# A change to a kernel

A Trainium2 kernel in Tile. Each change is traced through the code before it is run; then its result is given, and at the end why.

## The inputs

From the reference program:

~~~python
D_MODEL = 1024
BATCH = 1
SEQ = 512
DEPTH = 1
ROPE_THETA = 500000.0
EPS = 1e-6
Q_BLOCK = 128
D_FF = 2816
MLA_HEADS = 8
MLA_Q_RANK = 256
MLA_KV_RANK = 128
MLA_NOPE = 64
MLA_ROPE = 32
MLA_V = 64
MLA_WIDTH = MLA_HEADS * MLA_V
DIFF_HEADS = 4
DIFF_HEAD_DIM = 64
DIFF_ROT = DIFF_HEAD_DIM // 4
DIFF_WIDTH = DIFF_HEADS * 2 * DIFF_HEAD_DIM
IN_SPLITS = (MLA_Q_RANK, MLA_KV_RANK, MLA_ROPE, DIFF_WIDTH, DIFF_WIDTH, DIFF_WIDTH, D_MODEL, D_MODEL)
IN_COLS = sum(IN_SPLITS)
kernel_name = "hybrid_mla_diffattn_gated_macaron"
_first_inputs = setup_inputs
_narrow_inputs = setup_inputs
~~~

The reference program's inputs, by name, type and shape:

~~~text
x: float32 [1, 512, 1024]
positions: int32 [1, 512]
ffn1_norm: float32 [1, 1024]
ffn1_w_gate: float32 [1, 1024, 2816]
ffn1_w_up: float32 [1, 1024, 2816]
ffn1_w_down: float32 [1, 2816, 1024]
mix_norm: float32 [1, 1024]
w_in: float32 [1, 1024, 4000]
mla_q_norm: float32 [1, 256]
mla_w_uq: float32 [1, 256, 768]
mla_kv_norm: float32 [1, 128]
mla_w_ukv: float32 [1, 128, 1024]
diff_lam_q1: float32 [1, 64]
diff_lam_k1: float32 [1, 64]
diff_lam_q2: float32 [1, 64]
diff_lam_k2: float32 [1, 64]
diff_subln: float32 [1, 128]
w_proj_mla: float32 [1, 512, 1024]
w_proj_diff: float32 [1, 512, 1024]
w_out: float32 [1, 1024, 1024]
ffn2_norm: float32 [1, 1024]
ffn2_w_gate: float32 [1, 1024, 2816]
ffn2_w_up: float32 [1, 1024, 2816]
ffn2_w_down: float32 [1, 2816, 1024]
final_norm: float32 [1024]
~~~

## The kernel

This version passes the check below.

~~~python
import math
from contextlib import ExitStack
import concourse.bass as bass
import concourse.tile as tile
from concourse import mybir
from concourse._compat import with_exitstack
F32 = mybir.dt.float32
F32R = mybir.dt.float32r
I32 = mybir.dt.int32
AF = mybir.ActivationFunctionType
ALU = mybir.AluOpType
AX = mybir.AxisListType
P = 128
T = 512
NB = T // P
DM = 1024
KT = DM // P
FF = 2816
FT = FF // P
EPS = 1e-6
NH = 8
NOPE = 64
ROPE = 32
VD = 64
DH = 4
HD = 64
ROT = 16
MLA_SCALE = (NOPE + ROPE) ** -0.5
DIFF_SCALE = HD ** -0.5
LAM_INIT = 0.8 - 0.6 * math.exp(-0.3 * 0)
TWO_PI = 2.0 * math.pi
C1 = 6.28125
C2 = TWO_PI - C1
PI_LO = 3.1415925
MAGIC = 12582912.0
RSQRT_MAGIC = float(0x5F3759DF)
BIG = 1e30
BF16 = mybir.dt.bfloat16
EN = mybir.EngineType
WARM = 10
CUT = 448
MLA_LAG = 2
MLA_FILL = (2, 2, 3, 3)
DIFF_FILL = 3
def as_f32(ap):
    return ap.bitcast(F32)
@with_exitstack
def hybrid_layer_kernel(ctx: ExitStack, tc: tile.TileContext, x, positions,
                        ffn1_norm, ffn1_w_gate, ffn1_w_up, ffn1_w_down, mix_norm, w_in,
                        mla_q_norm, mla_w_uq, mla_kv_norm, mla_w_ukv,
                        diff_lam_q1, diff_lam_k1, diff_lam_q2, diff_lam_k2, diff_subln,
                        w_proj_mla, w_proj_diff, w_out,
                        ffn2_norm, ffn2_w_gate, ffn2_w_up, ffn2_w_down, final_norm,
                        rope_const, out):
    nc = tc.nc
    vec, act, pool, pe = nc.vector, nc.scalar, nc.gpsimd, nc.tensor
    const = ctx.enter_context(tc.tile_pool(name="const", bufs=1))
    small = ctx.enter_context(tc.tile_pool(name="small", bufs=4))
    wraw = ctx.enter_context(tc.tile_pool(name="wraw", bufs=2))
    wspl = ctx.enter_context(tc.tile_pool(name="wspl", bufs=3))
    psum = ctx.enter_context(tc.tile_pool(name="psum", bufs=2, space=bass.MemoryType.PSUM))
    BANKS = dict(gb=2, sc=3, tp=2, pv=1)
    def bank(tag="gb"):
        return psum.tile([P, T], F32, name="bank_" + tag, tag=tag, bufs=BANKS[tag])
    ident = const.tile([P, P], F32, name="ident")
    pool.memset(ident, 1.0)
    pool.affine_select(out=ident, in_=ident, compare_op=ALU.is_equal, fill=0.0, base=0,
                       pattern=[[-1, P]], channel_multiplier=1)
    ones = const.tile([P, 1], F32, name="ones")
    pool.memset(ones, 1.0)
    cmask = const.tile([P, T], F32, name="cmask")
    pool.memset(cmask, 0.0)
    pool.affine_select(out=cmask[:, T - P:T], in_=cmask[:, T - P:T], compare_op=ALU.is_ge, fill=-BIG,
                       base=0, pattern=[[-1, P]], channel_multiplier=1)
    def load(view, eng=None):
        _, a, b = view.shape
        t = wraw.tile([P, a, b], F32, name="raw", tag="raw")
        (eng or nc.sync).dma_start(out=t, in_=view)
        return t
    def split(src, eng=None):
        shape = list(src.shape)
        hi = wspl.tile(shape, F32R, name="whi", tag="whi")
        lo = wspl.tile(shape, F32R, name="wlo", tag="wlo")
        act.copy(hi, src)
        (eng or vec).tensor_tensor(out=lo, in0=src, in1=as_f32(hi), op=ALU.subtract)
        return hi, lo
    def kview(w, c0, c1):
        return w[0].rearrange("(a p) n -> p a n", p=P)[:, :, c0:c1]
    def mm3(ps, wh, wl, xh, xl, start, stop):
        pe.matmul(ps, wl, xh, start=start, stop=False)
        pe.matmul(ps, wh, xh, start=False, stop=False)
        pe.matmul(ps, wh, xl, start=False, stop=stop)
    def gemm(ps, whl, sel, xs):
        wh, wl = whl
        n = len(xs)
        for k, (xh, xl) in enumerate(xs):
            mm3(ps, sel(wh, k), sel(wl, k), xh, xl, k == 0, k == n - 1)
    def gemm_steps(ps, whl, sel, xs):
        wh, wl = whl
        n = len(xs)
        for k, (xh, xl) in enumerate(xs):
            mm3(ps, sel(wh, k), sel(wl, k), xh, xl, k == 0, k == n - 1)
            if k < n - 1:
                yield
    def kcols(w, k):
        return w[:, k, :]
    gain_groups = (((ffn1_norm, "ffn1", 8),),
                   ((mix_norm, "mix", 8), (ffn2_norm, "ffn2", 8), (mla_q_norm, "q", 2), (mla_kv_norm, "kv", 1),
                    (diff_subln, "sub", 1)))
    gains = {}
    def load_gains(where, group, eng):
        rows = sum(n for _, _, n in group)
        grow = where.tile([rows, P], F32, name="grow", tag=f"grow{rows}")
        r0 = 0
        for ap, name, n in group:
            eng.dma_start(out=grow[r0:r0 + n, :], in_=ap.rearrange("o (a p) -> (o a) p", p=P))
            r0 += n
        return grow
    def turn_gains(group, grow):
        rows = grow.shape[0]
        gc = const.tile([P, rows], F32, name="gc", tag=f"gc{rows}")
        ps = bank("pv")
        pe.transpose(ps[:, 0:rows], grow, ident[0:rows, 0:rows])
        vec.tensor_copy(gc, ps[:, 0:rows])
        r0 = 0
        for _, name, n in group:
            gains[name] = gc[:, r0:r0 + n]
            r0 += n
    def gain(name, k):
        return gains[name][:, k:k + 1]
    def rsqrt_cols(ssq, inv_n, n, name):
        v = small.tile([P, n], F32, name="rs_v")
        vec.tensor_scalar(out=v, in0=ssq, scalar1=inv_n, scalar2=EPS, op0=ALU.mult, op1=ALU.add)
        i = small.tile([P, n], I32, name="rs_i")
        vec.tensor_scalar(out=i, in0=v.bitcast(I32), scalar1=1, scalar2=None, op0=ALU.logical_shift_right)
        y = small.tile([P, n], F32, name=name, tag="rs_y")
        vec.tensor_scalar(out=y.bitcast(I32), in0=i, scalar1=-1.0, scalar2=RSQRT_MAGIC,
                          op0=ALU.mult, op1=ALU.add)
        h = small.tile([P, n], F32, name="rs_h")
        vec.tensor_scalar(out=h, in0=v, scalar1=-0.5, scalar2=None, op0=ALU.mult)
        for _ in range(3):
            t = small.tile([P, n], F32, name="rs_t")
            vec.tensor_tensor(out=t, in0=y, in1=y, op=ALU.mult)
            vec.tensor_tensor(out=t, in0=t, in1=h, op=ALU.mult)
            vec.scalar_tensor_tensor(out=y, in0=t, scalar=1.5, in1=y, op0=ALU.add, op1=ALU.mult)
        return y
    def bcast_cols(r):
        ps = bank("sc")
        for tb in range(NB):
            pe.matmul(ps[:, tb * P:(tb + 1) * P], r[:, tb:tb + 1].broadcast_to([P, P]), ident,
                      start=True, stop=True)
        return ps
    def ssq_cols(sq):
        ps = bank("sc")
        for tb in range(NB):
            pe.matmul(ps[:, tb:tb + 1], sq[:, tb * P:(tb + 1) * P], ones, start=True, stop=True)
        return ps[:, 0:NB]
    Rb = const.tile([P, T], F32, name="Rb")
    dram = ctx.enter_context(tc.tile_pool(name="dram", bufs=1, space=bass.MemoryType.DRAM))
    x1d = dram.tile([KT, P, T], F32, name="x1d")
    xg_stack = ExitStack()
    xgp = xg_stack.enter_context(tc.tile_pool(name="xgp", bufs=KT))
    ffn1_stack = ExitStack()
    xpool = ffn1_stack.enter_context(tc.tile_pool(name="xpool", bufs=1))
    work = ffn1_stack.enter_context(tc.tile_pool(name="work", bufs=2))
    xt = [xpool.tile([P, T], F32, name=f"xt{k}") for k in range(KT)]
    def gain_split(src, gain):
        xh = xgp.tile([P, T], F32R, name="xh", tag="xh")
        xl = xgp.tile([P, T], F32R, name="xl", tag="xl")
        act.activation(xh, src, AF.Copy, scale=gain)
        vec.scalar_tensor_tensor(out=xl, in0=src, scalar=gain, in1=as_f32(xh), op0=ALU.mult, op1=ALU.subtract)
        return xh, xl
    def set_R(r):
        ps = bcast_cols(r)
        vec.tensor_copy(Rb, ps)
    tbl = ExitStack()
    tcs = tbl.enter_context(tc.tile_pool(name="tcs", bufs=1, side="right"))
    tbl_a = ExitStack()
    tqk = tbl_a.enter_context(tc.tile_pool(name="tqk", bufs=1, side="right"))
    with tc.tile_pool(name="xnat", bufs=1) as xnp:
        xn = xnp.tile([P, NB, DM], F32, name="xn")
        xv = x[0].rearrange("(b p) d -> p b d", p=P)
        grow1 = load_gains(xnp, gain_groups[0], act)
        grow2 = load_gains(xnp, gain_groups[1], pool)
        early = []
        for c in range(4):
            cs = slice(c * 256, (c + 1) * 256)
            nc.sync.dma_start(out=xn[:, :, cs], in_=xv[:, :, cs])
            if c == 0:
                early.append(load(kview(ffn1_w_gate, 0, P)))
        early.append(load(kview(ffn1_w_up, 0, P)))
        warm = xnp.tile([P, T], BF16, name="warm")
        vec.memset(warm, 0.0)
        with tc.manual_schedule(engines={EN.PE, EN.Activation, EN.DVE}):
            ps_first = [bank(), bank()]
            first_w = [[xnp.tile([P, KT, P], F32R, name=f"first_{n}{j}") for n in ("hi", "lo")] for j in range(2)]
            xg = []
            tps = {}
            def turn(*ks):
                for k in ks:
                    ps = tps[k] = bank(("sc", "tp", "sc", "tp", "sc", "pv", "sc", "tp")[k])
                    for tb in range(NB):
                        pe.transpose(ps[:, tb * P:(tb + 1) * P], xn[:, tb, k * P:(k + 1) * P], ident)
            def first_gemm(j, *ks):
                wh, wl = first_w[j]
                for k in ks:
                    mm3(ps_first[j], wh[:, k, :], wl[:, k, :], xg[k][0], xg[k][1], k == 0, k == KT - 1)
            def split_x(*ks):
                for k in ks:
                    xg.append(gain_split(tps[k], gain("ffn1", k)))
            def split_w(j, halves=(0, 1)):
                wh, wl = first_w[j]
                for h in halves:
                    ks = slice(4 * h, 4 * h + 4)
                    act.copy(wh[:, ks, :], early[j][:, ks, :])
                    vec.tensor_tensor(out=wl[:, ks, :], in0=early[j][:, ks, :], in1=as_f32(wh[:, ks, :]),
                                      op=ALU.subtract)
            def keep_x(*ks):
                for k in ks:
                    act.copy(xt[k], tps[k])
            for _ in range(WARM):
                pe.matmul(ps_first[1], warm[:, 0:P], warm, start=True, stop=True)
            turn(0, 1)
            turn_gains(gain_groups[0], grow1)
            turn(2, 3)
            split_w(0, (0,))
            split_x(0, 1)
            split_w(0, (1,))
            first_gemm(0, 0, 1)
            split_x(2, 3)
            keep_x(0, 1)
            turn(4, 5)
            first_gemm(0, 2, 3)
            split_x(4, 5)
            keep_x(2, 3)
            split_w(1)
            turn(6, 7)
            first_gemm(0, 4, 5)
            split_x(6, 7)
            first_gemm(1, 0, 1, 2, 3)
            keep_x(4, 5, 6, 7)
            first_gemm(0, 6, 7)
            first_gemm(1, 4, 5, 6, 7)
            ssq = small.tile([P, NB], F32, name="ssq0")
            for tb in range(NB):
                junk = xnp.tile([P, DM], F32, name="junk", tag=f"junk{tb % 2}")
                if tb % 2:
                    act.activation(junk, xn[:, tb, :], AF.Square, accum_out=ssq[:, tb:tb + 1])
                else:
                    vec.tensor_tensor_reduce(out=junk, in0=xn[:, tb, :], in1=xn[:, tb, :], scale=1.0, scalar=0.0,
                                             op0=ALU.mult, op1=ALU.add, accum_out=ssq[:, tb:tb + 1])
            turn_gains(gain_groups[1], grow2)
        r0 = rsqrt_cols(ssq, 1.0 / DM, NB, "r0")
        subg = const.tile([P, 1], F32, name="subg")
        vec.tensor_scalar(out=subg, in0=gain("sub", 0), scalar1=1.0 - LAM_INIT, scalar2=None, op0=ALU.mult)
    def sumsq_add(work, acc, k, src):
        if k == 0:
            vec.tensor_tensor(out=acc, in0=src, in1=src, op=ALU.mult)
        else:
            sq = work.tile([P, T], F32, name="sq", tag="sq")
            act.activation(sq, src, AF.Square)
            vec.tensor_tensor(out=acc, in0=acc, in1=sq, op=ALU.add)
    def ffn_up(work, hp, w_gate, w_up, xg, r, first=None, extra=None):
        hs = []
        def finish(ps_g, ps_u):
            g = work.tile([P, T], F32, name="g", tag="g")
            u = work.tile([P, T], F32, name="u", tag="u")
            vec.tensor_tensor(out=g, in0=ps_g, in1=Rb, op=ALU.mult)
            act.activation(g, g, AF.Silu)
            vec.tensor_tensor(out=u, in0=ps_u, in1=Rb, op=ALU.mult)
            vec.scalar_tensor_tensor(out=g, in0=g, scalar=0.5, in1=u, op0=ALU.mult, op1=ALU.mult)
            hh = hp.tile([P, T], F32R, name="hh", tag="hh")
            hl = hp.tile([P, T], F32R, name="hl", tag="hl")
            act.copy(hh, g)
            vec.tensor_tensor(out=hl, in0=g, in1=as_f32(hh), op=ALU.subtract)
            hs.append((hh, hl))
        f = 0 if first is None else 1
        while f < FT:
            if extra is not None:
                extra(f)
            n = 1 if f % 2 else 2
            raw_g = load(kview(w_gate, f * P, (f + n) * P))
            raw_u = load(kview(w_up, f * P, (f + n) * P))
            for s in range(n):
                ps_g, ps_u = (bank("tp"), bank("sc")) if (f + s) % 2 else (bank(), bank())
                gemm(ps_g, split(raw_g[:, :, s * P:(s + 1) * P]), kcols, xg)
                if r is not None:
                    set_R(r)
                    r = None
                gemm(ps_u, split(raw_u[:, :, s * P:(s + 1) * P]), kcols, xg)
                if first is not None:
                    finish(*first)
                    first = None
                finish(ps_g, ps_u)
            f += n
        return hs
    rc = const.tile([P, 20], F32, name="rc")
    pool.dma_start(out=rc, in_=rope_const)
    tables = [(tqk if j < 3 else tcs).tile([P, T], F32, name=f"table{j}") for j in range(5)]
    t_even, t_odd, t_kr, t_cos, t_sin = tables
    def rope_table(f):
        j = f // 2 - 2
        if f % 2 or not 0 <= j < 5:
            return
        c = rc[:, 4 * j:4 * j + 4]
        t = tables[j]
        pos = work.tile([P, T], I32, name="pos", tag="sq")
        pool.dma_start(out=pos, in_=positions[0].partition_broadcast(P))
        a = work.tile([P, T], F32, name="ang", tag="g")
        kk = work.tile([P, T], F32, name="kk", tag="u")
        vec.tensor_copy(a, pos)
        vec.tensor_scalar(out=a, in0=a, scalar1=c[:, 0:1], scalar2=None, op0=ALU.mult)
        vec.tensor_scalar(out=kk, in0=a, scalar1=c[:, 1:2], scalar2=1.0 / TWO_PI, op0=ALU.add, op1=ALU.mult)
        vec.tensor_scalar(out=kk, in0=kk, scalar1=MAGIC, scalar2=None, op0=ALU.add)
        vec.tensor_scalar(out=kk, in0=kk, scalar1=MAGIC, scalar2=None, op0=ALU.subtract)
        vec.scalar_tensor_tensor(out=a, in0=kk, scalar=-C1, in1=a, op0=ALU.mult, op1=ALU.add)
        vec.scalar_tensor_tensor(out=a, in0=kk, scalar=-C2, in1=a, op0=ALU.mult, op1=ALU.add)
        vec.tensor_scalar(out=a, in0=a, scalar1=c[:, 1:2], scalar2=PI_LO, op0=ALU.add, op1=ALU.min)
        vec.tensor_scalar(out=a, in0=a, scalar1=-PI_LO, scalar2=None, op0=ALU.max)
        act.activation(t, a, AF.Sin)
        vec.tensor_scalar(out=t, in0=t, scalar1=c[:, 2:3], scalar2=c[:, 3:4], op0=ALU.mult, op1=ALU.add)
    with tc.tile_pool(name="h1", bufs=FT) as hp:
        hs = ffn_up(work, hp, ffn1_w_gate, ffn1_w_up, xg, r0, ps_first, rope_table)
        xg = []
        acc = work.tile([P, T], F32, name="acc", tag="u")
        wd = ffn1_w_down[0].rearrange("(a p) n -> p a n", p=P)
        for n2 in range(KT // 2):
            pss = [bank(), bank()]
            for f0, f1 in ((0, 8), (8, 16), (16, 22)):
                raw = load(wd[:, f0:f1, n2 * 256:(n2 + 1) * 256])
                for s in range(2):
                    wh, wl = split(raw[:, :, s * P:(s + 1) * P])
                    for f in range(f0, f1):
                        mm3(pss[s], wh[:, f - f0, :], wl[:, f - f0, :], hs[f][0], hs[f][1], f == 0, f == FT - 1)
            for s in range(2):
                k = n2 * 2 + s
                vec.tensor_tensor(out=xt[k], in0=xt[k], in1=pss[s], op=ALU.add)
                pool.dma_start(out=x1d[k], in_=xt[k])
                xg.append(gain_split(xt[k], gain("mix", k)))
                sumsq_add(work, acc, k, xt[k])
    r1 = rsqrt_cols(ssq_cols(acc), 1.0 / DM, NB, "r1")
    r1c = const.tile([P, NB], F32, name="r1c")
    vec.tensor_copy(r1c, r1)
    ffn1_stack.close()
    off = dict(cq=0, ckv=256, kr=384, dq=416, dk=928, dv=1440, gm=1952, gd=2976)
    mix = ExitStack()
    ymp = mix.enter_context(tc.tile_pool(name="ymp", bufs=NH // 2))
    ep = mix.enter_context(tc.tile_pool(name="ep", bufs=3))
    zp = mix.enter_context(tc.tile_pool(name="zp", bufs=2))
    qad = dram.tile([DH, 4, 64, T], F32, name="qad")
    kad = dram.tile([DH, 4, 64, T], F32, name="kad")
    kld = dram.tile([DH, P, T], F32, name="kld")
    gd_ = {nm: dram.tile([KT, P, T], F32, name=f"{nm}_d") for nm in ("gm", "gd")}
    dvd = dram.tile([P, DH, NB, 2, P], F32, name="dvd")
    mla = ExitStack()
    ml = mla.enter_context(tc.tile_pool(name="ml", bufs=1))
    lat = ExitStack()
    lt = lat.enter_context(tc.tile_pool(name="lt", bufs=1))
    tmp_stack = ExitStack()
    tp = tmp_stack.enter_context(tc.tile_pool(name="tp", bufs=1))
    def lat_norm(pss, gname, inv_n, name):
        hls = []
        sqa = ep.tile([P, T], F32, name="lsq", tag="e")
        for j, ps in enumerate(pss):
            z = ep.tile([P, T], F32, name="z", tag="e")
            vec.tensor_tensor(out=z, in0=ps, in1=Rb, op=ALU.mult)
            zh = lt.tile([P, T], F32R, name=f"{name}h{j}")
            zl = lt.tile([P, T], F32R, name=f"{name}l{j}")
            g = gain(gname, j)
            act.activation(zh, z, AF.Copy, scale=g)
            vec.scalar_tensor_tensor(out=zl, in0=z, scalar=g, in1=as_f32(zh), op0=ALU.mult, op1=ALU.subtract)
            hls.append((zh, zl))
            if j == 0:
                act.activation(sqa, z, AF.Square)
            else:
                act.activation(z, z, AF.Square)
                vec.tensor_tensor(out=sqa, in0=sqa, in1=z, op=ALU.add)
        return hls, rsqrt_cols(ssq_cols(sqa), inv_n, NB, f"r_{name}")
    raw = load(kview(w_in, 0, 256))
    ps_cq = [bank(), bank()]
    gemm(ps_cq[0], split(raw[:, :, 0:P]), kcols, xg)
    gemm(ps_cq[1], split(raw[:, :, P:2 * P]), kcols, xg)
    set_R(r1)
    raw = load(kview(w_in, 256, 416))
    ps_ckv = bank("tp")
    gemm(ps_ckv, split(raw[:, :, 0:P]), kcols, xg)
    cq, rq = lat_norm(ps_cq, "q", 1.0 / 256, "cq")
    wkr = tp.tile([P, KT, P], F32R, name="wkr")
    for d, s0, s1 in ((0, 0, 32), (32, 16, 32), (48, 0, 16)):
        n = s1 - s0
        src = raw[:, :, P + s0:P + s1]
        act.copy(wkr[:, :, d:d + n], src)
        vec.tensor_tensor(out=wkr[:, :, 64 + d:64 + d + n], in0=src, in1=as_f32(wkr[:, :, d:d + n]),
                          op=ALU.subtract)
    ps_k = bank("tp")
    for k in range(KT):
        pe.matmul(ps_k, wkr[:, k, :], xg[k][0], start=(k == 0), stop=False)
        pe.matmul(ps_k, wkr[:, k, :], xg[k][1], start=False, stop=(k == KT - 1))
    rq_ps = bcast_cols(rq)
    ckv, rkv = lat_norm([ps_ckv], "kv", 1.0 / 128, "ckv")
    ch, cl = ckv[0]
    for t in (t_even, t_odd):
        vec.tensor_tensor(out=t, in0=t, in1=rq_ps, op=ALU.mult)
    for t in (t_kr, t_cos, t_sin):
        vec.tensor_tensor(out=t, in0=t, in1=Rb, op=ALU.mult)
    rep = tp.tile([P, P], F32, name="rep")
    vec.tensor_copy(rep[:, 0:32], ident[:, 0:32])
    for j in range(1, 4):
        vec.tensor_tensor(out=rep[:, 0:32], in0=rep[:, 0:32], in1=ident[:, 32 * j:32 * j + 32], op=ALU.add)
    for j in range(1, 4):
        vec.tensor_copy(rep[:, 32 * j:32 * j + 32], rep[:, 0:32])
    krt = tp.tile([P, T], F32, name="krt")
    vec.tensor_tensor(out=krt, in0=ps_k, in1=t_kr, op=ALU.mult)
    ps_kr = bank("sc")
    pe.matmul(ps_kr, rep, krt, start=True, stop=True)
    kt_h = [ml.tile([P, T], F32R, name=f"kth{o}") for o in range(2)]
    kt_l = [ml.tile([P, T], F32R, name=f"ktl{o}") for o in range(2)]
    for o in range(2):
        rows = slice(64, 128) if o == 0 else slice(0, 64)
        act.copy(kt_h[o][rows, :], ps_kr[rows, :])
        vec.tensor_tensor(out=kt_l[o][rows, :], in0=ps_kr[rows, :], in1=as_f32(kt_h[o][rows, :]), op=ALU.subtract)
    pss = [bank(t) for t in ("gb", "gb", "tp", "pv")]
    dvv = w_in[0].rearrange("(a p) n -> p a n", p=P)[:, :, off["dv"]:off["dv"] + 512]
    for k4 in range(2):
        raw = load(dvv[:, 4 * k4:4 * k4 + 4, :])
        for k2 in range(2):
            wh, wl = split(raw[:, 2 * k2:2 * k2 + 2, :])
            for kk in range(2):
                k = 4 * k4 + 2 * k2 + kk
                for tb in range(NB):
                    ts = slice(tb * P, (tb + 1) * P)
                    xh, xl = xg[k][0][:, ts], xg[k][1][:, ts]
                    pe.matmul(pss[tb], xh, wl[:, kk, :], start=(k == 0), stop=False)
                    pe.matmul(pss[tb], xh, wh[:, kk, :], start=False, stop=False)
                    pe.matmul(pss[tb], xl, wh[:, kk, :], start=False, stop=(k == KT - 1))
    rkvb = lt.tile([P, T], F32, name="rkvb")
    vec.tensor_copy(rkvb, bcast_cols(rkv))
    lamv = tp.tile([P, 4, HD], F32, name="lamv")
    for j, ap in enumerate((diff_lam_q1, diff_lam_k1, diff_lam_q2, diff_lam_k2)):
        pool.dma_start(out=lamv[:, j, :], in_=ap[0].partition_broadcast(P))
    nlam = const.tile([P, 1], F32, name="nlam")
    lsum = small.tile([P, 2], F32, name="lsum")
    for j in range(2):
        lj = small.tile([P, HD], F32, name="lj", bufs=1)
        vec.tensor_tensor(out=lj, in0=lamv[:, 2 * j, :], in1=lamv[:, 2 * j + 1, :], op=ALU.mult)
        vec.tensor_reduce(out=lsum[:, j:j + 1], in_=lj, axis=AX.X, op=ALU.add)
    act.activation(lsum, lsum, AF.Exp)
    vec.tensor_tensor(out=nlam, in0=lsum[:, 0:1], in1=lsum[:, 1:2], op=ALU.subtract)
    vec.tensor_scalar(out=nlam, in0=nlam, scalar1=-1.0, scalar2=-LAM_INIT, op0=ALU.mult, op1=ALU.add)
    for tb in range(NB):
        vh = zp.tile([P, T], F32R, name="vh", tag="zh")
        vl = zp.tile([P, T], F32R, name="vl", tag="zl")
        act.activation(vh, pss[tb], AF.Copy, scale=r1c[:, tb:tb + 1])
        vec.scalar_tensor_tensor(out=vl, in0=pss[tb], scalar=r1c[:, tb:tb + 1], in1=as_f32(vh),
                                 op0=ALU.mult, op1=ALU.subtract)
        nc.sync.dma_start(out=dvd[:, :, tb, 0, :], in_=as_f32(vh).rearrange("p (h c) -> p h c", c=P))
        nc.sync.dma_start(out=dvd[:, :, tb, 1, :], in_=as_f32(vl).rearrange("p (h c) -> p h c", c=P))
    tmp_stack.close()
    rawq = wraw.tile([P, 2, NH, NOPE + ROPE], F32, name="rawq", tag="raw")
    nc.sync.dma_start(out=rawq, in_=mla_w_uq[0].rearrange("(a p) (h c) -> p a h c", p=P, c=NOPE + ROPE))
    uqh = [wspl.tile([P, NH, P], F32R, name="whi", tag="whi") for _ in range(2)]
    uql = [wspl.tile([P, NH, P], F32R, name="wlo", tag="wlo") for _ in range(2)]
    even = ((0, 0, 96), (96, 80, 96), (112, 64, 80))
    odd = ((64, 0, 64), (32, 64, 96), (0, 80, 96), (16, 64, 80))
    for a in range(2):
        for o, cs in ((0, even), (1, odd)):
            for d, s0, s1 in cs:
                dh = uqh[a][:, o::2, d:d + s1 - s0]
                src = rawq[:, a, o::2, s0:s1]
                act.copy(dh, src)
                vec.tensor_tensor(out=uql[a][:, o::2, d:d + s1 - s0], in0=src, in1=as_f32(dh), op=ALU.subtract)
    qf = []
    for h in range(NH):
        ps = bank(("gb", "sc")[h % 2])
        for a in range(2):
            mm3(ps, uqh[a][:, h, :], uql[a][:, h, :], cq[a][0], cq[a][1], a == 0, a == 1)
        q = ml.tile([P, T], F32, name=f"qf{h}")
        vec.tensor_tensor(out=q, in0=ps, in1=(t_even, t_odd)[h % 2], op=ALU.mult)
        qf.append(q)
    rawkv = wraw.tile([P, NH, P], F32, name="rawkv", tag="raw")
    nc.sync.dma_start(out=rawkv, in_=mla_w_ukv[0].rearrange("p (h c) -> p h c", c=P))
    kvh = wspl.tile([P, 2, NH, NOPE], F32R, name="whi", tag="whi")
    kvl = wspl.tile([P, 2, NH, NOPE], F32R, name="wlo", tag="wlo")
    src = rawkv.rearrange("p h (g c) -> p g h c", g=2)
    act.copy(kvh, src)
    vec.tensor_tensor(out=kvl, in0=src, in1=as_f32(kvh), op=ALU.subtract)
    kf = []
    for pr in range(NH // 2):
        ps = bank(("gb", "sc")[pr % 2])
        sel = slice(2 * pr, 2 * pr + 2)
        mm3(ps, kvh[:, 0, sel, :].rearrange("p h c -> p (h c)"), kvl[:, 0, sel, :].rearrange("p h c -> p (h c)"),
            ch, cl, True, True)
        k = ml.tile([P, T], F32, name=f"kf{pr}")
        vec.tensor_tensor(out=k, in0=ps, in1=rkvb, op=ALU.mult)
        kf.append(k)
    vt = ml.tile([P, NB, NH // 2, 2, P], F32R, name="vt")
    for tb in range(NB):
        ps = bank(("tp", "tp", "pv", "gb")[tb])
        ts = slice(tb * P, (tb + 1) * P)
        pe.matmul(ps, ch[:, ts], kvl[:, 1], start=True, stop=False)
        pe.matmul(ps, ch[:, ts], kvh[:, 1], start=False, stop=False)
        pe.matmul(ps, cl[:, ts], kvh[:, 1], start=False, stop=True)
        pv = ps.rearrange("p (a o c) -> p a o c", o=2, c=VD)
        for o in range(2):
            hi = vt[:, tb, :, o, o * 64:o * 64 + 64]
            lo = vt[:, tb, :, o, 64 - o * 64:128 - o * 64]
            act.activation(hi, pv[:, :, o, :], AF.Copy, scale=rkv[:, tb:tb + 1])
            vec.scalar_tensor_tensor(out=lo, in0=pv[:, :, o, :], scalar=rkv[:, tb:tb + 1], in1=as_f32(hi),
                                     op0=ALU.mult, op1=ALU.subtract)
    lat.close()
    tbl_a.close()
    def softmax_block(ps, i, scale, nmax, den):
        n = (i + 1) * P
        e = ep.tile([P, T], F32, name="e", tag="e")
        vec.tensor_tensor_reduce(out=ps[:, 0:n], in0=ps[:, 0:n], in1=cmask[:, T - n:T], op0=ALU.add, op1=ALU.min,
                                 scale=-scale, scalar=3e38, accum_out=nmax)
        act.activation(e[:, 0:n], ps[:, 0:n], AF.Exp, bias=nmax, scale=-1.0, accum_out=den)
        return e
    def make_gates(nm, n2):
        raw = load(kview(w_in, off[nm] + n2 * 256, off[nm] + (n2 + 1) * 256))
        for s in range(2):
            yield
            ps = bank()
            yield from gemm_steps(ps, split(raw[:, :, s * P:(s + 1) * P], pool if nm == "gm" else vec), kcols, xg)
            g = zp.tile([P, T], F32, name="gate", tag="z")
            vec.tensor_tensor(out=g, in0=ps, in1=Rb, op=ALU.mult)
            act.activation(g, g, AF.Tanh, scale=0.5)
            nc.sync.dma_start(out=gd_[nm][n2 * 2 + s], in_=g)
    sws = [zp.tile([P, T], F32, name=f"sw{j}", bufs=1) for j in range(2)]
    for t in sws:
        pool.memset(t, 0.0)
    def diff_qk(h):
        for j, nm in enumerate(("dq", "dk")):
            yield
            raw = load(kview(w_in, off[nm] + h * P, off[nm] + (h + 1) * P))
            ps = bank()
            yield from gemm_steps(ps, split(raw), kcols, xg)
            zr = zp.tile([P, T], F32, name="zr", bufs=1)
            act.copy(zr, ps)
            sw = sws[j]
            for r in (0, 64):
                nc.sync.dma_start(out=sw[r:r + 8, :], in_=zr[r + 8:r + 16, :])
                nc.sync.dma_start(out=sw[r + 8:r + 16, :], in_=zr[r:r + 8, :])
            z = zp.tile([P, T], F32, name="z")
            vec.tensor_tensor(out=z, in0=ps, in1=t_cos, op=ALU.mult)
            vec.tensor_tensor(out=sw, in0=sw, in1=t_sin, op=ALU.mult)
            vec.tensor_tensor(out=z, in0=z, in1=sw, op=ALU.add)
            zh = zp.tile([P, T], F32R, name="zh", tag="zh")
            zl = zp.tile([P, T], F32R, name="zl", tag="zl")
            act.copy(zh, z)
            vec.tensor_tensor(out=zl, in0=z, in1=as_f32(zh), op=ALU.subtract)
            hi = [as_f32(zh[64 * u:64 * u + 64, :]) for u in range(2)]
            if nm == "dq":
                for u in range(2):
                    nc.sync.dma_start(out=qad[h, 3 * u], in_=hi[u])
                nc.sync.dma_start(out=qad[h, 1:3].rearrange("s r t -> (s r) t"), in_=as_f32(zl))
            else:
                for u in range(4):
                    nc.sync.dma_start(out=kad[h, u], in_=hi[u // 2])
                nc.sync.dma_start(out=kld[h], in_=as_f32(zl))
    jobs = [diff_qk(0), make_gates("gm", 0), diff_qk(1), make_gates("gm", 1), make_gates("gm", 2), make_gates("gm", 3)]
    stream = (u for job in jobs for u in job)
    def fill(n=1):
        for _ in range(n):
            if next(stream, "end") == "end":
                return
    ptp = mla.enter_context(tc.tile_pool(name="ptp", bufs=2))
    ym = []
    qhl, pts, yfs = {}, {}, {}
    def mla_prepare(h):
        pr, o = divmod(h, 2)
        rows = slice(o * 64, o * 64 + 64)
        act.copy(kt_h[o][rows, :], kf[pr][rows, :])
        vec.tensor_tensor(out=kt_l[o][rows, :], in0=kf[pr][rows, :], in1=as_f32(kt_h[o][rows, :]), op=ALU.subtract)
        qh = ptp.tile([P, T], F32R, name="qh", tag="qh")
        ql = ptp.tile([P, T], F32R, name="ql", tag="ql")
        act.copy(qh, qf[h])
        vec.tensor_tensor(out=ql, in0=qf[h], in1=as_f32(qh), op=ALU.subtract)
        qhl[h] = qh, ql
    def mla_scores(h, i):
        o = h % 2
        qh, ql = qhl[h]
        n = (i + 1) * P
        qs = slice(i * P, (i + 1) * P)
        ps = bank("sc")
        mm3(ps[:, 0:n], qh[:, qs], ql[:, qs], kt_h[o][:, 0:n], kt_l[o][:, 0:n], True, True)
        st = small.tile([P, 3], F32, name="st", tag="st", bufs=8)
        e = softmax_block(ps, i, MLA_SCALE, st[:, 0:1], st[:, 1:2])
        vec.reciprocal(st[:, 2:3], st[:, 1:2])
        vec.tensor_scalar(out=e[:, 0:n], in0=e[:, 0:n], scalar1=st[:, 2:3], scalar2=None, op0=ALU.mult)
        return e
    def mla_turn(h, i, e):
        if i == 0:
            pts[h] = [ptp.tile([P, 13, P], F32R, name=n, tag=n) for n in ("pth", "ptl")]
        pth, ptl = pts[h]
        ps = bank("tp")
        for j in range(i + 1):
            pe.transpose(ps[:, j * P:(j + 1) * P], e[:, j * P:(j + 1) * P], ident)
        pv = ps[:, 0:(i + 1) * P].rearrange("p (j c) -> p j c", c=P)
        blocks = slice(i, i + 3 * i + 1, 3)
        act.copy(pth[:, blocks, :], pv)
        vec.tensor_tensor(out=ptl[:, blocks, :], in0=pv, in1=as_f32(pth[:, blocks, :]), op=ALU.subtract)
    def mla_values(h):
        pr, o = divmod(h, 2)
        pth, ptl = pts.pop(h)
        if o == 0:
            yfs[pr] = ptp.tile([P, T], F32, name="yf", tag="yf", bufs=1)
        yf = yfs[pr]
        ps = bank("pv")
        for j in range(NB):
            qs = slice(j * P, T)
            ks = slice(4 * j, 3 * j + NB)
            pe.matmul(ps[:, qs], vt[:, j, pr, o, :], pth[:, ks, :], start=(j == 0), stop=False)
            pe.matmul(ps[:, qs], vt[:, j, pr, o, :], ptl[:, ks, :], start=False, stop=(j == NB - 1))
        hi, lo = slice(o * 64, o * 64 + 64), slice(64 - o * 64, 128 - o * 64)
        act.copy(yf[hi, :], ps[lo, :])
        vec.tensor_tensor(out=yf[hi, :], in0=ps[hi, :], in1=yf[hi, :], op=ALU.add)
        if o:
            yh = ymp.tile([P, T], F32R, name="ymh", tag="ymh")
            yl = ymp.tile([P, T], F32R, name="yml", tag="yml")
            act.copy(yh, yf)
            vec.tensor_tensor(out=yl, in0=yf, in1=as_f32(yh), op=ALU.subtract)
            ym.append((yh, yl))
    steps = [(h, i) for h in range(NH) for i in range(NB)]
    mla_prepare(0)
    es = {}
    for k in range(len(steps) + MLA_LAG + 2):
        if k < len(steps):
            h, i = steps[k]
            es[k] = mla_scores(h, i)
            if i == 1 and h + 1 < NH:
                mla_prepare(h + 1)
        b = k - MLA_LAG
        if 0 <= b < len(steps):
            mla_turn(*steps[b], es.pop(b))
        c = b - 1
        if c >= 0 and c % NB == NB - 1 and c < len(steps):
            mla_values(c // NB)
        fill(MLA_FILL[k % 4])
    mla.close()
    fill(1000)
    gp = mix.enter_context(tc.tile_pool(name="gp", bufs=1))
    df_stack = ExitStack()
    df = df_stack.enter_context(tc.tile_pool(name="df", bufs=2))
    yd = []
    jobs = [diff_qk(2), make_gates("gd", 0), diff_qk(3), make_gates("gd", 1), make_gates("gd", 2), make_gates("gd", 3)]
    stream = (u for job in jobs for u in job)
    heads = {}
    def diff_load(h):
        qa = df.tile([P, 2, T], F32R, name="qa")
        ka = df.tile([P, 2, T], F32R, name="ka")
        kl = df.tile([P, T], F32R, name="kl")
        dv = df.tile([P, NB, 2 * P], F32R, name="dv")
        act.dma_start(out=as_f32(qa), in_=qad[h].rearrange("(s a) r t -> (a r) s t", s=2))
        act.dma_start(out=as_f32(ka), in_=kad[h].rearrange("(s a) r t -> (a r) s t", s=2))
        act.dma_start(out=as_f32(kl), in_=kld[h])
        act.dma_start(out=as_f32(dv), in_=dvd[:, h].rearrange("p b u c -> p b (u c)"))
        heads[h] = qa, ka, kl, dv, df.tile([P, NB, P], F32, name="o4"), small.tile([P, 8, NB], F32, name="hst", bufs=2)
    def diff_scores(h, i):
        qa, ka, kl, _, _, hst = heads[h]
        n = (i + 1) * P
        qs = slice(i * P, (i + 1) * P)
        es = []
        for s in range(2):
            rs = slice(s * 64, s * 64 + 64)
            ps = bank("sc")
            pe.matmul(ps[:, 0:n], qa[:, s, qs], ka[:, s, 0:n], start=True, stop=False)
            pe.matmul(ps[:, 0:n], qa[rs, s, qs], kl[rs, 0:n], start=False, stop=True)
            es.append(softmax_block(ps, i, DIFF_SCALE, hst[:, s, i:i + 1], hst[:, 2 + s, i:i + 1]))
            fill(DIFF_FILL)
        e1, e2 = es
        c = hst[:, 4, i:i + 1]
        vec.reciprocal(c, hst[:, 3, i:i + 1])
        vec.tensor_scalar(out=c, in0=c, scalar1=hst[:, 2, i:i + 1], scalar2=nlam, op0=ALU.mult, op1=ALU.mult)
        vec.scalar_tensor_tensor(out=e1[:, 0:n], in0=e2[:, 0:n], scalar=c, in1=e1[:, 0:n], op0=ALU.mult, op1=ALU.add)
        return e1
    def diff_turn(i, e):
        n = (i + 1) * P
        pt = [df.tile([P, T], F32R, name=f"pt{s}") for s in range(2)]
        ps = bank("tp")
        for j in range(i + 1):
            pe.transpose(ps[:, j * P:(j + 1) * P], e[:, j * P:(j + 1) * P], ident)
        act.copy(pt[0][:, 0:n], ps[:, 0:n])
        vec.tensor_tensor(out=pt[1][:, 0:n], in0=ps[:, 0:n], in1=as_f32(pt[0][:, 0:n]), op=ALU.subtract)
        return pt
    def diff_values(h, i, pt):
        _, _, _, dv, o4, hst = heads[h]
        ps = bank("pv")
        for j in range(i + 1):
            for s in range(2):
                pe.matmul(ps[:, 0:2 * P], pt[s][:, j * P:(j + 1) * P], dv[:, j, :],
                          start=(j == 0 and s == 0), stop=(j == i and s == 1))
        o = o4[:, i, :]
        act.copy(o, ps[:, P:2 * P])
        vec.tensor_tensor(out=o, in0=ps[:, 0:P], in1=o, op=ALU.add)
        osq = df.tile([P, P], F32, name="osq")
        act.activation(osq, o, AF.Square, accum_out=hst[:, 5, i:i + 1])
    def diff_finish(h):
        _, _, _, _, o4, hst = heads.pop(h)
        r1_ = hst[:, 6, :]
        vec.reciprocal(r1_, hst[:, 2, :])
        vec.tensor_tensor(out=hst[:, 7, :], in0=r1_, in1=r1_, op=ALU.mult)
        vec.tensor_tensor(out=hst[:, 7, :], in0=hst[:, 7, :], in1=hst[:, 5, :], op=ALU.mult)
        rn = rsqrt_cols(hst[:, 7, :], 1.0 / (2 * HD), NB, "r_o")
        vec.tensor_tensor(out=rn, in0=rn, in1=r1_, op=ALU.mult)
        for i in range(NB):
            vec.tensor_scalar(out=o4[:, i, :], in0=o4[:, i, :], scalar1=rn[:, i:i + 1], scalar2=None, op0=ALU.mult)
        return o4
    def diff_out(h, o4):
        yps = bank("tp")
        for i in range(NB):
            pe.transpose(yps[:, i * P:(i + 1) * P], o4[:, i, :], ident)
        yh = gp.tile([P, T], F32R, name=f"ydh{h}")
        yl = gp.tile([P, T], F32R, name=f"ydl{h}")
        act.activation(yh, yps, AF.Copy, scale=subg)
        vec.scalar_tensor_tensor(out=yl, in0=yps, scalar=subg, in1=as_f32(yh), op0=ALU.mult, op1=ALU.subtract)
        yd.append((yh, yl))
    diff_load(0)
    steps = [(h, i) for h in range(DH) for i in range(NB)]
    pend = {}
    for k in range(len(steps) + 7):
        if k < len(steps):
            h, i = steps[k]
            if i == 1 and h + 1 < DH:
                diff_load(h + 1)
            pend["e", k] = diff_scores(h, i)
        if 0 <= k - 1 < len(steps):
            pend["pt", k - 1] = diff_turn(steps[k - 1][1], pend.pop(("e", k - 1)))
        if 0 <= k - 2 < len(steps):
            diff_values(*steps[k - 2], pend.pop(("pt", k - 2)))
        h, i = divmod(k - 3, NB)
        if i == NB - 1 and 0 <= h < DH:
            pend["o", h] = diff_finish(h)
        h, i = divmod(k - 6, NB)
        if i == NB - 1 and 0 <= h < DH:
            diff_out(h, pend.pop(("o", h)))
    fill(1000)
    sums = [gp.tile([P, T], F32, name=f"sum{n}") for n in range(KT)]
    def project(wp, ys, nm, n2):
        raw = load(kview(wp, n2 * 256, (n2 + 1) * 256))
        for s in range(2):
            ps = bank()
            gemm(ps, split(raw[:, :, s * P:(s + 1) * P]), kcols, ys)
            n = n2 * 2 + s
            g = gp.tile([P, T], F32, name="gate", bufs=3)
            act.dma_start(out=g, in_=gd_[nm][n])
            if nm == "gm":
                vec.scalar_tensor_tensor(out=sums[n], in0=g, scalar=1.0, in1=ps, op0=ALU.add, op1=ALU.mult)
            else:
                vec.scalar_tensor_tensor(out=g, in0=g, scalar=1.0, in1=ps, op0=ALU.add, op1=ALU.mult)
                vec.tensor_tensor(out=sums[n], in0=sums[n], in1=g, op=ALU.add)
    for n2 in range(KT // 2):
        project(w_proj_mla, ym, "gm", n2)
    df_stack.close()
    tbl.close()
    mg = []
    mgs = ExitStack()
    x2p = ctx.enter_context(tc.tile_pool(name="x2p", bufs=1, side="right"))
    x2n = x2p.tile([P, NB, DM], F32, name="x2n")
    mgp = mgs.enter_context(tc.tile_pool(name="mgp", bufs=KT, side="right"))
    for n2 in range(KT // 2):
        project(w_proj_diff, yd, "gd", n2)
        for n in (2 * n2, 2 * n2 + 1):
            g = sums[n]
            mh = mgp.tile([P, T], F32R, name="mh")
            ml_ = mgp.tile([P, T], F32R, name="ml")
            act.copy(mh, g)
            vec.tensor_tensor(out=ml_, in0=g, in1=as_f32(mh), op=ALU.subtract)
            mg.append((mh, ml_))
    mix.close()
    xr = mgs.enter_context(tc.tile_pool(name="xr", bufs=3))
    acc = xr.tile([P, T], F32, name="acc2", bufs=1)
    xg = []
    def turn_x2(k, xk):
        ps = bank("tp")
        for tb in range(NB):
            pe.transpose(ps[:, tb * P:(tb + 1) * P], xk[:, tb * P:(tb + 1) * P], ident)
        act.copy(x2n[:, :, k * P:(k + 1) * P], ps.rearrange("p (b c) -> p b c", c=P))
    last = None
    for n2 in range(KT // 2):
        raw = load(kview(w_out, n2 * 256, (n2 + 1) * 256))
        for s in range(2):
            k = n2 * 2 + s
            xk = xr.tile([P, T], F32, name="xk")
            act.dma_start(out=xk, in_=x1d[k])
            ps = bank()
            gemm(ps, split(raw[:, :, s * P:(s + 1) * P]), kcols, mg)
            if last:
                turn_x2(*last)
            vec.scalar_tensor_tensor(out=xk, in0=ps, scalar=0.5, in1=xk, op0=ALU.mult, op1=ALU.add)
            xg.append(gain_split(xk, gain("ffn2", k)))
            sumsq_add(xr, acc, k, xk)
            last = k, xk
    r2 = rsqrt_cols(ssq_cols(acc), 1.0 / DM, NB, "r2")
    turn_x2(*last)
    mgs.close()
    hp = ctx.enter_context(tc.tile_pool(name="h2", bufs=FT, side="right"))
    wk = ExitStack()
    hs = ffn_up(wk.enter_context(tc.tile_pool(name="work2", bufs=2)), hp, ffn2_w_gate, ffn2_w_up, xg, r2)
    wk.close()
    xg_stack.close()
    fin = ctx.enter_context(tc.tile_pool(name="fin", bufs=1))
    gfin = fin.tile([P, DM], F32, name="gfin")
    pool.dma_start(out=gfin, in_=final_norm.partition_broadcast(P))
    wd = ffn2_w_down[0].rearrange("(a p) n -> p a n", p=P)
    pss = [[bank(a), bank(b)] for a, b in (("sc", "sc"), ("sc", "tp"), ("tp", "pv"), ("gb", "gb"))]
    def down(tb, f, wh, wl, c0, c1):
        hh, hl = hs[f]
        ts, cs = slice(tb * P, (tb + 1) * P), slice(c0, c1)
        ps = pss[tb][c0 // T][:, c0 % T:(c1 - 1) % T + 1]
        first = f == 0 and c0 % T == 0
        pe.matmul(ps, hh[:, ts], wl[:, cs], start=first, stop=False)
        pe.matmul(ps, hh[:, ts], wh[:, cs], start=False, stop=False)
        pe.matmul(ps, hl[:, ts], wh[:, cs], start=False, stop=(f == FT - 1))
    NLAST = 4
    last = []
    for f2 in range(FT // 2):
        raw = load(wd[:, 2 * f2:2 * f2 + 2, :])
        for s in range(2):
            f = 2 * f2 + s
            if f < FT - NLAST:
                wh, wl = split(raw[:, s, :])
                for tb in range(NB):
                    down(tb, f, wh, wl, 0, T)
                    down(tb, f, wh, wl, T, DM)
            else:
                wh = fin.tile([P, DM], F32R, name=f"lwh{f}")
                wl = fin.tile([P, DM], F32R, name=f"lwl{f}")
                act.copy(wh, raw[:, s, :])
                vec.tensor_tensor(out=wl, in0=raw[:, s, :], in1=as_f32(wh), op=ALU.subtract)
                last.append((f, wh, wl))
    gx = fin.tile([P, DM], F32, name="gx")
    eps = fin.tile([P, 1], F32, name="eps")
    pool.memset(eps, EPS)
    for tb in range(NB):
        xo = x2n[:, tb, :]
        end = tb == NB - 1
        m0, m1, v, hv, sd, y, t = [fin.tile([P, 1], F32, name=f"fs{j}", bufs=2) for j in range(7)]
        for j, m in enumerate((m0, m1)):
            cs = slice(j * T, (j + 1) * T)
            for f, wh, wl in last:
                down(tb, f, wh, wl, j * T, (j + 1) * T)
            vec.tensor_tensor(out=xo[:, cs], in0=xo[:, cs], in1=pss[tb][j], op=ALU.add)
            junk = fin.tile([P, T], F32, name="junk", bufs=2)
            act.activation(junk, xo[:, cs], AF.Square, accum_out=m)
            if end:
                (pool if j else vec).tensor_tensor(out=gx[:, cs], in0=xo[:, cs], in1=gfin[:, cs], op=ALU.mult)
            if j == 0:
                act.activation(m0, m0, AF.Identity, scale=1.0 / DM, bias=eps)
        act.activation(sd, m1, AF.Sqrt, scale=1.0 / DM, bias=m0)
        vec.tensor_scalar(out=v, in0=m1, scalar1=1.0 / DM, scalar2=m0, op0=ALU.mult, op1=ALU.add)
        vec.reciprocal(y, sd)
        vec.tensor_scalar(out=hv, in0=v, scalar1=-0.5, scalar2=None, op0=ALU.mult)
        vec.tensor_scalar(out=t, in0=y, scalar1=y, scalar2=hv, op0=ALU.mult, op1=ALU.mult)
        vec.tensor_scalar(out=y, in0=t, scalar1=1.5, scalar2=y, op0=ALU.add, op1=ALU.mult)
        rows = slice(tb * P, (tb + 1) * P)
        if end:
            act.activation(xo[:, 0:CUT], gx[:, 0:CUT], AF.Copy, scale=y)
            vec.tensor_scalar(out=xo[:, CUT:], in0=gx[:, CUT:], scalar1=y, scalar2=None, op0=ALU.mult)
            act.dma_start(out=out[0, rows, 0:CUT], in_=xo[:, 0:CUT])
            nc.sync.dma_start(out=out[0, rows, CUT:], in_=xo[:, CUT:])
        else:
            act.activation(xo, xo, AF.Copy, scale=y)
            pool.tensor_tensor(out=xo, in0=xo, in1=gfin, op=ALU.mult)
            nc.sync.dma_start(out=out[0, rows, :], in_=xo)
_INS = ['x', 'positions', 'ffn1_norm', 'ffn1_w_gate', 'ffn1_w_up', 'ffn1_w_down', 'mix_norm', 'w_in',
        'mla_q_norm', 'mla_w_uq', 'mla_kv_norm', 'mla_w_ukv', 'diff_lam_q1', 'diff_lam_k1', 'diff_lam_q2',
        'diff_lam_k2', 'diff_subln', 'w_proj_mla', 'w_proj_diff', 'w_out', 'ffn2_norm', 'ffn2_w_gate',
        'ffn2_w_up', 'ffn2_w_down', 'final_norm']
_OUTS = [((1, T, DM), 'float32')]
def _rope_const():
    import numpy as np
    def freqs(rot):
        return np.power(5e5, -2.0 * np.arange(rot // 2) / rot)
    def rows(kinds):
        c = np.zeros((P, 4), np.float64)
        c[:, 3] = 0.0
        for p, (kind, f) in enumerate(kinds):
            if kind == "one":
                c[p] = (0, 0, 0, 1)
            elif kind == "zero":
                c[p] = (0, 0, 0, 0)
            elif kind == "cos":
                c[p] = (f, math.pi / 2, 1, 0)
            else:
                c[p] = (f, 0, 1, 0)
        return c
    f32_, f16_ = freqs(ROPE), freqs(ROT)
    one = [("one", 0)]
    cos32 = [("cos", f) for f in f32_] * 2
    sin32 = [("sin", -f) for f in f32_] + [("sin", f) for f in f32_]
    dcos = [("cos", f) for f in f16_] * 2 + one * (HD - ROT)
    dsin = [("sin", -f) for f in f16_] + [("sin", f) for f in f16_] + [("zero", 0)] * (HD - ROT)
    ts = (one * 64 + cos32 + sin32, sin32 + cos32 + one * 64, (cos32 + sin32) * 2, dcos * 2, dsin * 2)
    return np.ascontiguousarray(np.concatenate([rows(t) for t in ts], axis=1).astype(np.float32))
def kernel(**inputs):
    import numpy as _np
    import concourse.bacc as _bacc
    import concourse.tile as _tile
    from concourse.bass_utils import run_bass_kernel_spmd as _run
    nc = _bacc.Bacc("TRN2", target_bir_lowering=False, num_devices=1)
    arrays, args = {}, []
    feeds = [(n, _np.ascontiguousarray(inputs[n])) for n in _INS] + [("rope_const", _rope_const())]
    for name, a in feeds:
        arrays[f"in_{name}_dram"] = a
        args.append(nc.dram_tensor(f"in_{name}_dram", a.shape, mybir.dt.from_np(a.dtype), kind="ExternalInput").ap())
    for i, (shape, dtype) in enumerate(_OUTS):
        dt = mybir.dt.from_np(_np.dtype(dtype))
        args.append(nc.dram_tensor(f"out_{i}_dram", shape, dt, kind="ExternalOutput").ap())
    with _tile.TileContext(nc) as tc:
        hybrid_layer_kernel(tc, *args)
    r = _run(nc, [arrays], core_ids=[0])
    return r.results[0]["out_0_dram"]
~~~

## The check

Each version is built for the chip and then run in the instruction-level simulator with its race detector on. The run must end, and the outputs must be finite and agree with the reference within bounds. A version can fail by a data race, a semaphore race, a deadlock, NaN or inf, wrong values, a read of memory that it has not written, or a refusal by the build. The simulator fills memory that was never written with NaN and refuses most reads of bytes that still belong to an earlier tile. Tile gives a tile its slot at its first write; tiles of one tag take their slots in the order in which the code first writes them, while other ready work may be reordered; a deadlock over slots is found when the kernel is built.

## Change 1, to the kernel above

~~~diff
--- before.py
+++ after.py
@@ -37,11 +37,11 @@
 BIG = 1e30
 BF16 = mybir.dt.bfloat16
 EN = mybir.EngineType
-WARM = 10
+WARM = 8
 CUT = 448
-MLA_LAG = 2
+MLA_LAG = 3
 MLA_FILL = (2, 2, 3, 3)
-DIFF_FILL = 3
+DIFF_FILL = (2, 3, 3, 3)
 def as_f32(ap):
     return ap.bitcast(F32)
 @with_exitstack
@@ -667,7 +667,7 @@
             pe.matmul(ps[:, 0:n], qa[:, s, qs], ka[:, s, 0:n], start=True, stop=False)
             pe.matmul(ps[:, 0:n], qa[rs, s, qs], kl[rs, 0:n], start=False, stop=True)
             es.append(softmax_block(ps, i, DIFF_SCALE, hst[:, s, i:i + 1], hst[:, 2 + s, i:i + 1]))
-            fill(DIFF_FILL)
+            fill(DIFF_FILL[i])
         e1, e2 = es
         c = hst[:, 4, i:i + 1]
         vec.reciprocal(c, hst[:, 3, i:i + 1])
~~~

### Trace

1. The diff, in order.
   - `WARM = 8`: two fewer warm-up matmuls into `ps_first[1]`.
   - `MLA_LAG = 3`: `mla_turn` and `mla_values` run one trip later; this touches tag "e" of `ep` (bufs=3), the "tp" banks, `pth`/`ptl`, and the loop length.
   - `DIFF_FILL = (2, 3, 3, 3)` with `fill(DIFF_FILL[i])`: changes how far `stream` advances between diff steps. The stream writes `qad`, `kad`, `kld` and `gd_`.

2. WARM. The loop issues `pe.matmul(ps_first[1], warm[:, 0:P], warm, start=True, stop=True)`, now 8 times. `first_gemm(1, 0, ...)` begins that bank with `k == 0` as start. The Trainium skill's PSUM page says such a first matmul clears the bits and overwrites, so the count does not reach the result.

3. MLA_LAG against `ep`. Trip 3 makes e3 while e0, e1 and e2 are live, because `mla_turn(*steps[b], es.pop(b))` for b=0 comes after `mla_scores`. Does e3 wait for ever? Its first write is the Exp on ACT, needing e0's slot. The only remaining readers of e0 are the PE transposes of turn 0. They need normalised e0 (written in trip 0) and a "tp" bank, whose earlier `vt` users are evacuated. Neither depends on e3. PE's preceding scores(3) matmuls need an "sc" bank, one of 3, freed by exp(0).

4. A middle trip: exp(5) needs e2 released by the transposes of turn 2. Those need the "tp" bank of turn 0, freed by `act.copy(pth...)` and the subtract of trip 3, both ahead of exp(5) in code. The chain moves forward even if each engine runs in code order, so there is no cycle.

5. MLA loop end: 32+3+2 = 37 trips, k=0..36. The last turn is at k=34; `mla_values(7)` needs c=31, k=35. Turn and values keep their mutual spacing, so the two `pth` slots serve as designed. `MLA_FILL[k % 4]` stays in range, and `fill(1000)` drains the first stream, including heads 0 and 1, before the diff phase.

6. DIFF_FILL index: `i` is 0..3, so the tuple index is legal. Are stream writes still placed before their reads? Jobs begin `diff_qk(2), make_gates("gd", 0), diff_qk(3)`. `gemm_steps` over 8 entries of `xg` yields 7 times. One `yield` precedes each gemm, giving 8 per j and 16 per `diff_qk`; `make_gates` likewise gives 2 x 8 = 16.

7. Yield numbers: `diff_qk(2)` 1-16, gates 17-32, `diff_qk(3)` 33-48. Code following a job's last yield runs on the next resume. Thus the final `kad`/`kld` writes of head 2 need resume 17, and those of head 3 need resume 49.

8. Head 2: `diff_load(2)` is called at k=5, ahead of `diff_scores`. Each `diff_scores` calls fill twice: 4 resumes for i=0, otherwise 6. For k=0..4 the sum is 4+6+6+6+4 = 26, at least 17. Head 2 is written in time.

9. Head 3: `diff_load(3)` runs at k=9 (h=2, i=1). For k=0..8 the sum is 22+22+4 = 48, against 49 required. With the old constant it was 9 x 6 = 54. At resume 48 the generator stands at the last `gemm_steps` yield of "dk": the k=7 matmuls, `zr`, and the stores `kad[h, u]` and `kld[h]` have not been issued. `qad[3]` was stored at resume 41, so only the key side is missing.

10. Does anything reorder the stores ahead of the load? `act.dma_start(out=as_f32(ka), in_=kad[h]...)` and the `kl` load are traced first; the stores come with the first fill of diff_scores(9), so the dependency on `kad[3]` is write-after-read. `kad` and `kld` are whole DRAM tiles already written for heads 0-2, but the head 3 slices have no earlier writer. The loads read unwritten bytes, NaN in the simulator, for head 3.

11. Remaining: `fill(1000)` after the loop still finishes all "gd" gates before `project` reads `gd_`.

12. Ranking: the lag and warm-up changes close. The certain fault is the read of `kad[3]` and `kld[3]` one resume before their stores, on every schedule. The forecast is a read of memory never written.

Verdict before the run: it reads memory that it has not written, or goes out of bounds (chance of passing: 4 in 100).

### Result

The version produced NaN or inf.

~~~text
NonfiniteError: kad_2662 has 131072 nan elements, 100%
~~~

## Trying a fix

Step 9 found this fault. The message's 131072 elements, 100% NaN, equal 4 x 64 x 512, the size of one `kad[h]` slice. Only `kad[3]` lacks its store when read: 48 resumes precede `diff_load(3)`, and 49 are needed. Moving the load one trip later supplies them.

~~~diff
--- before.py
+++ after.py
@@ -722,5 +722,5 @@
         if k < len(steps):
             h, i = steps[k]
-            if i == 1 and h + 1 < DH:
+            if i == 2 and h + 1 < DH:
                 diff_load(h + 1)
             pend["e", k] = diff_scores(h, i)
~~~

At k=10 the sum is 22+22+4+6 = 54 resumes, past the 49 that the stores of `kad[3]` and `kld[3]` need; head 2 loads after 32, needing 17. Each load still precedes its scores by two trips, and the two slots of `qa`, `ka`, `kl` and `dv` are released no later relative to it. The remaining risk is a fault of `MLA_LAG = 3` that shows only later in the run, which seems small. Chance of passing: 94 in 100.

The patched version passed the check.

The run confirms that loading at `i == 2` removes the NaN with all of change 1 kept; the patched version was not run on a chip. The patch cures the fault but gives up one trip of lead for each load. "Only `kad[3]` lacks its store when read" is false: `kld[3]` lacked its store too. A `fill()` before `diff_load(h + 1)` would also supply resume 49, untested.

## Why change 1 failed

Tile takes dependencies from the order in which the code is traced, so a load traced before any store to its bytes has no producer, and the later store follows the load. Nothing in `diff_load` checks that `diff_qk` has finished. The old constant protected these lines only by its count: 54 resumes, five more than needed.

On a chip (not run) the load would take whatever bytes DRAM held, so head 3 would be wrong there too.

The trace in hindsight. The forecast named the right cause, though the check lists the result as NaN or inf and not as a read of unwritten memory. Step 9 decided it, and its counts hold, as do the 26 resumes of step 8. Step 10 correctly put the load ahead of the stores in traced order and predicted NaN in the bytes that it reads. The message does not say which head is meant, which the count of resumes gives as 3, nor does it name `kld`, which follows from the same code. The patched version keeps `MLA_LAG = 3`, which settles the slot doubt of steps 3 to 5 for the check. No step rested on left-out lines.

To carry over. When a change alters how many generator resumes feed a producer of DRAM data, sum the resumes before each load and compare them with the resume that issues the last store the load needs, which can be one past the producer's last yield; here that one was missing.
